# A change to a kernel

A Trainium2 kernel in Tile. Each change is traced through the code before it is run; then its result is given, and at the end why.

## The inputs

From the reference program:

~~~python
D_MODEL = 1024
BATCH = 1
SEQ = 512
DEPTH = 2
HEAD_DIM = 64
ATT_HEADS = 6
CONV_GROUPS = 4
RWKV_HEADS = 6
ATT_W = ATT_HEADS * HEAD_DIM
CONV_W = CONV_GROUPS * HEAD_DIM
RWKV_W = RWKV_HEADS * HEAD_DIM
D_MIX = ATT_W + CONV_W + RWKV_W
DIFF_HALF = HEAD_DIM // 2
CONV_K = 3
DECAY_LORA = 64
ICLR_LORA = 64
GATE_LORA = 128
RWKV_SPLITS = (RWKV_W, RWKV_W, RWKV_W, DECAY_LORA, ICLR_LORA, GATE_LORA)
RWKV_COLS = 3 * RWKV_W + DECAY_LORA + ICLR_LORA + GATE_LORA
N_IN = 3 * ATT_W + 3 * CONV_W + RWKV_COLS
D_FF = 4 * D_MODEL
Q_BLOCK = 128
NORM_EPS = 1e-6
GN_EPS = 64e-5
kernel_name = 'hymba_diffattn_shortconv_rwkv7'
_drawn_inputs = setup_inputs
def setup_inputs(seed: int = 0) -> dict:
    key = jax.random.key(seed)
    ks = iter(jax.random.split(key, 32))
    f32 = jnp.float32
    nrm = lambda shape, scale: jax.random.normal(next(ks), shape, f32) * scale
    uni = lambda shape: jax.random.uniform(next(ks), shape, f32)
    L = DEPTH
    return {
        'x': nrm((BATCH, SEQ, D_MODEL), 1.0),
        'norm_mix_g': 1.0 + nrm((L, D_MODEL), 0.02),
        'w_in': nrm((L, D_MODEL, N_IN), D_MODEL ** -0.5),
        'lam_q1': nrm((L, DIFF_HALF), 0.1),
        'lam_k1': nrm((L, DIFF_HALF), 0.1),
        'lam_q2': nrm((L, DIFF_HALF), 0.1),
        'lam_k2': nrm((L, DIFF_HALF), 0.1),
        'subln_g': 1.0 + nrm((L, HEAD_DIM), 0.02),
        'conv_w': nrm((L, CONV_K, CONV_W), CONV_K ** -0.5),
        'shift_mu': uni((L, RWKV_COLS)),
        'rwkv_w0': -6.0 + 5.0 * uni((L, RWKV_W)),
        'rwkv_w_up': nrm((L, DECAY_LORA, RWKV_W), 0.1 * DECAY_LORA ** -0.5),
        'rwkv_a0': nrm((L, RWKV_W), 0.1),
        'rwkv_a_up': nrm((L, ICLR_LORA, RWKV_W), 0.5 * ICLR_LORA ** -0.5),
        'rwkv_g_up': nrm((L, GATE_LORA, RWKV_W), GATE_LORA ** -0.5),
        'rwkv_k_k': 0.85 + nrm((L, RWKV_W), 0.02),
        'rwkv_k_a': 1.0 + nrm((L, RWKV_W), 0.02),
        'rwkv_r_k': nrm((L, RWKV_HEADS, HEAD_DIM), 0.1),
        'lnx_g': 1.0 + nrm((L, RWKV_W), 0.02),
        'lnx_b': nrm((L, RWKV_W), 0.02),
        'w_out': nrm((L, D_MIX, D_MODEL), D_MIX ** -0.5),
        'norm_mlp_g': 1.0 + nrm((L, D_MODEL), 0.02),
        'w_mlp_up': nrm((L, D_MODEL, D_FF), D_MODEL ** -0.5),
        'w_mlp_down': nrm((L, D_FF, D_MODEL), D_FF ** -0.5),
        'final_norm_g': 1.0 + nrm((D_MODEL,), 0.02),
    }
def setup_inputs(seed=0):
    import zlib
    import numpy as np
    out = dict(_drawn_inputs(seed))
    spreads = {}
    factors = {'lam_q1': 4.0,
     'subln_g': 4.887,
     'rwkv_w_up': 8.0,
     'rwkv_a0': 3.852,
     'rwkv_k_k': 5.642,
     'rwkv_k_a': 6.025,
     'lnx_g': 8.0,
     'lnx_b': 7.828,
     'final_norm_g': 2.87}
    for name, (base, spread) in spreads.items():
        noise = np.random.default_rng([zlib.crc32(name.encode()), seed]).standard_normal(out[name].shape)
        drawn = base * np.exp(spread * noise) if base else spread * noise
        out[name] = __import__('jax').numpy.asarray(drawn.astype(out[name].dtype))
    for name, factor in factors.items():
        out[name] = (out[name] * factor).astype(out[name].dtype)
    return out
~~~

## The kernel

This version passes the check below. Parts that the changes do not touch are left out, as marked.

~~~python
import math
from contextlib import ExitStack
import numpy as np
import concourse.bass as bass
import concourse.tile as tile
from concourse import mybir
from concourse._compat import with_exitstack
F32 = mybir.dt.float32
F32R = mybir.dt.float32r
BF16 = mybir.dt.bfloat16
I32 = mybir.dt.int32
AF = mybir.ActivationFunctionType
ALU = mybir.AluOpType
AX = mybir.AxisListType
PSUM = bass.MemoryType.PSUM
L = 2
D = 1024
S = 512
P = 128
NK = D // P
NB = S // P
C = 64
NCH = S // C
HD = 64
ATT_H = 6
EPS = 1e-6
GN_EPS = 64e-5
NG_IN = 26
NG_OUT = 8
NG_UP = 32
NG_DN = 32
K_ORD = (0, 5, 3, 1, 6, 4, 2, 7)
K_EARLY = 6
NG = NG_IN + NG_OUT + NG_UP + NG_DN
C_GMIX, C_GMLP, C_SUB, C_CONV, C_MU = 0, 8, 16, 17, 23
C_A0, C_KK, C_KA, C_RK, C_LG, C_LB = 34, 37, 40, 43, 46, 49
N_PRM = 52
K_ID, K_TRI, K_CENT, K_BONE, K_GM, K_LV = 0, 128, 256, 384, 512, 640
K_CAUS = K_LV + C
K_BO2 = K_CAUS + 128
N_CST = K_BO2 + 2
def _constants():
    c = np.zeros((P, N_CST), np.float32)
    i = np.arange(P)
    same = (i[:, None] // C) == (i[None, :] // C)
    c[:, K_ID:K_ID + P] = np.eye(P)
    c[:, K_TRI:K_TRI + P] = np.where(same & (i[:, None] <= i[None, :]), -math.exp(-0.5), 0.0)
    c[:, K_CENT:K_CENT + P] = np.eye(P) - np.where(same, 1.0 / HD, 0.0)
    c[:, K_BONE:K_BONE + P] = same
    s = (i % C)[:, None]
    t = np.arange(C)[None, :]
    c[:, K_GM:K_GM + C] = s < t
    c[:, K_GM + C:K_GM + 2 * C] = s <= t
    m = 16
    c[:, K_LV:K_LV + C] = (s // (2 * m) == t // (2 * m)) & ((s // m) % 2 == 0) & ((t // m) % 2 == 1)
    c[:, K_CAUS:K_CAUS + P] = np.where(i[None, :] <= i[:, None], 0.0, -3.0e38)
    c[:, K_BO2] = i < C
    c[:, K_BO2 + 1] = i >= C
    return c
@with_exitstack
def tile_trunk(ctx: ExitStack, tc: tile.TileContext, xT, wts, prm_d, cst_d, lora_d, gup_d, lam_d, fin_d, out):
    nc = tc.nc
    act, dve, pool, pe = nc.scalar, nc.vector, nc.gpsimd, nc.tensor
    cp = ctx.enter_context(tc.tile_pool(name="cp", bufs=1))
    wp = ctx.enter_context(tc.tile_pool(name="wp", bufs=2))
    ps = ctx.enter_context(tc.tile_pool(name="ps", bufs=2, space=PSUM))
    dp = ctx.enter_context(tc.tile_pool(name="dp", bufs=2, space=bass.MemoryType.DRAM))
    def psum(tag, bufs, name):
        return ps.tile([P, 512], F32, tag=tag, bufs=bufs, name=name)
    x = [cp.tile([P, S], F32, tag=f"x{j}", name=f"x{j}") for j in range(NK)]
# ... lines 71 to 73 left out
    prm = [cp.tile([P, N_PRM], F32, tag=f"prm{l}", name=f"prm{l}") for l in range(L)]
    for l in range(L):
        nc.scalar.dma_start(prm[l], prm_d[l])
    cst = cp.tile([P, N_CST], F32, tag="cst", name="cst")
    nc.scalar.dma_start(cst, cst_d)
    fin = cp.tile([P, NK], F32, tag="fin", name="fin")
    nc.scalar.dma_start(fin, fin_d)
    lamr = cp.tile([P, L, 2, 2, 32], F32, tag="lamr", name="lamr")
# ... lines 82 to 89 left out
    ones1 = cp.tile([P, 1], F32, tag="ones1", name="ones1")
    dve.memset(ones1, 1.0)
    idb = cp.tile([P, P], BF16, tag="idb", name="idb")
    dve.tensor_copy(idb, ident)
    causb = cp.tile([P, P], BF16, tag="causb", name="causb")
    dve.tensor_copy(causb, cst[:, K_CAUS:K_CAUS + P])
    drv = []
    for l in range(L):
        d = cp.tile([P, 16], F32, tag=f"drv{l}", name=f"drv{l}")
# ... lines 99 to 103 left out
    lpr = cp.tile([P, L, 2, 32], F32, tag="lpr", name="lpr")
    dve.tensor_tensor(lpr, lamr[:, :, :, 0, :], lamr[:, :, :, 1, :], ALU.mult)
    lsum = cp.tile([P, L, 2], F32, tag="lsum", name="lsum")
    dve.tensor_reduce(lsum, lpr, AX.X, ALU.add)
    lexp = cp.tile([P, L, 2], F32, tag="lexp", name="lexp")
    nlam = cp.tile([P, L], F32, tag="nlam", name="nlam")
    def lam_exp():
        act.activation(lexp.rearrange("p a b -> p (a b)"), lsum.rearrange("p a b -> p (a b)"), AF.Exp)
        for l in range(L):
            li = 0.8 - 0.6 * math.exp(-0.3 * l)
            dve.tensor_tensor(nlam[:, l:l + 1], lexp[:, l, 1:2], lexp[:, l, 0:1], ALU.subtract)
            dve.tensor_scalar(nlam[:, l:l + 1], nlam[:, l:l + 1], 1.0, -li, ALU.mult, ALU.add)
    def weights(g, k0=0, k1=NK):
        n = k1 - k0
        raw = wp.tile([P, NK, P], F32, tag="raw", bufs=2, name=f"raw{g}_{k0}")
        nc.sync.dma_start(raw[:, :n].rearrange("p k c -> p (k c)"), wts[g, :, k0 * P:k1 * P])
        hi = wp.tile([P, NK, P], F32R, tag="whi", bufs=2, name=f"whi{g}_{k0}")
        lo = wp.tile([P, NK, P], F32R, tag="wlo", bufs=2, name=f"wlo{g}_{k0}")
        act.copy(hi[:, :n], raw[:, :n])
        dve.tensor_tensor(lo[:, :n], raw[:, :n], hi[:, :n].bitcast(F32), ALU.subtract)
        return hi, lo
    def mm3(out_ps, w, acts, k0=0):
        hi, lo = w
        n = len(acts)
        for k, (ahi, alo) in enumerate(acts):
            pe.matmul(out_ps, hi[:, k], ahi, start=(k == 0), stop=False)
            pe.matmul(out_ps, hi[:, k], alo, start=False, stop=False)
            pe.matmul(out_ps, lo[:, k], ahi, start=False, stop=(k == n - 1))
    def rsqrt(y, xin, n, mul, add, mx=None):
        xx = cp.tile([P, 24], F32, tag="rsx", bufs=2, name="rsx")[:, :n]
        t = cp.tile([P, 24], F32, tag="rst", bufs=2, name="rst")[:, :n]
        if mx is None:
            dve.tensor_scalar(xx, xin, mul, add, ALU.mult, ALU.add)
        else:
            dve.tensor_scalar(xx, xin, mx, None, ALU.max)
        dve.tensor_scalar(t.bitcast(I32), xx.bitcast(I32), 1, None, ALU.logical_shift_right)
        dve.tensor_scalar(y.bitcast(I32), t.bitcast(I32), -1, 0x5F3759DF, ALU.mult, ALU.add)
        for _ in range(3):
            dve.tensor_tensor(t, y, y, ALU.mult)
            dve.scalar_tensor_tensor(t, t, -0.5, xx, ALU.mult, ALU.mult)
            dve.scalar_tensor_tensor(y, t, 1.5, y, ALU.add, ALU.mult)
    def act_split(hi, lo, src):
        act.copy(hi, src)
        dve.tensor_tensor(lo, src, hi.bitcast(F32), ALU.subtract)
    nrm = {}
    def norm_tile(j, key):
        sq = wp.tile([P, S], F32, tag="sq", bufs=2, name=f"sq{key}_{j}")
        act.activation(sq, x[j], AF.Square)
        if j == 0:
            acc = wp.tile([P, S], F32, tag="acc", bufs=1, name=f"acc{key}")
            nrm[key] = acc
            pool.tensor_copy(acc, sq)
        else:
            pool.tensor_tensor(nrm[key], nrm[key], sq, ALU.add)
    def norm_stat(key, square=False):
        acc = nrm[key]
        pt = psum("rp", 2, f"pss{key}")
        for b in range(NB):
            pe.matmul(pt[:, b:b + 1], acc[:, b * P:(b + 1) * P], ones1, start=True, stop=True)
        r = cp.tile([P, NB], F32, tag="rr", bufs=2, name=f"rr{key}")
        rsqrt(r, pt[:, :NB], NB, 1.0 / D, EPS)
        if square:
            dve.tensor_tensor(r, r, r, ALU.mult)
        rb = psum("rp", 2, f"prb{key}")
        for b in range(NB):
            pe.matmul(rb[:, b * P:(b + 1) * P], r[:, b:b + 1].to_broadcast([P, P]), ident, start=True, stop=True)
        rs = cp.tile([P, S], F32, tag="rs", bufs=1, name=f"rs{key}")
        act.copy(rs, rb)
        return rs
    def scaled(j, gcol, key):
        hi = cp.tile([P, S], F32R, tag=f"ahi{j}", name=f"ahi{key}_{j}")
        lo = cp.tile([P, S], F32R, tag=f"alo{j}", name=f"alo{key}_{j}")
        act.activation(hi, x[j], AF.Identity, scale=gcol)
        dve.scalar_tensor_tensor(lo, x[j], gcol, hi.bitcast(F32), ALU.mult, ALU.subtract)
        return hi, lo
    def head_stat(prod, key, tag, bufs):
        pt = psum(tag, bufs, f"phs{key}")
        for b in range(NB):
            pe.matmul(pt[:, 2 * b:2 * b + 2], prod[:, b * P:(b + 1) * P], bo2, start=True, stop=True)
        return pt[:, :2 * NB]
    def head_bcast(r, key, tag, bufs):
        rb = psum(tag, bufs, f"phb{key}")
        rw = cp.tile([P, 2 * NB, HD], F32, tag="rw" + tag, bufs=1, name=f"rw{key}")
        pool.tensor_copy(rw, r.unsqueeze(2).to_broadcast([P, 2 * NB, HD]))
        for b in range(NB):
            pe.transpose(rb[:, b * P:(b + 1) * P], rw[:, 2 * b:2 * b + 2].rearrange("p h f -> p (h f)"), ident)
        return rb
    for j in range(NK):
        norm_tile(j, "m0")
    acts = [scaled(j, prm[0][:, C_GMIX + j:C_GMIX + j + 1], "m0") for j in range(NK)]
    for l in range(L):
        pr = prm[l]
        dr = drv[l]
        wbase = l * NG
        key = f"m{l}"
        with ExitStack() as mx:
            mp = mx.enter_context(tc.tile_pool(name=f"mp{l}", bufs=1))
            lor = mp.tile([P, 2, 384], F32, tag="lor", name=f"lor{l}")
            nc.scalar.dma_start(lor, lora_d[l])
            gup = mp.tile([P, 384], F32, tag="gup", name=f"gup{l}")
            nc.scalar.dma_start(gup, gup_d[l])
            rs = None
            def proj(g, name):
                nonlocal rs
                pt = psum("mm", 2, f"pj{l}_{g}")
                mm3(pt, weights(wbase + g), acts)
                if rs is None:
                    rs = norm_stat(key)
                return pt
            def tmp(name, tag="tp", bufs=7):
                return mp.tile([P, S], F32, tag=tag, bufs=bufs, name=f"{name}_{l}")
            def shifted(g, n, out, name):
                pt = proj(g, name)
                p = mp.tile([P, S + 1], F32, tag="pe1", bufs=2, name=f"p{name}_{l}")
                dve.memset(p[:, 0:1], 0.0)
                dve.tensor_tensor(p[:, 1:], pt, rs, ALU.mult)
                d = tmp(f"d{name}")
                act.activation(d, p[:, 1:], AF.Identity, scale=dr[:, n:n + 1])
                dve.scalar_tensor_tensor(out, p[:, :S], pr[:, C_MU + n:C_MU + n + 1], d, ALU.mult, ALU.add)
                return out
            zwa = shifted(24, 9, mp.tile([P, S], F32, tag="zwa", name=f"zwa{l}"), "wa")
            th = mp.tile([C + 1, S], F32, tag="th", name=f"th{l}")
            act.activation(th[:C], zwa[:C], AF.Tanh)
            dve.memset(th[C:C + 1], 1.0)
            sg = mp.tile([P, NB, 384], F32, tag="sg", name=f"sg{l}")
            for b in range(NB):
                pw = psum("rp", 2, f"pw{l}_{b}")
                pe.matmul(pw[:, :384], th[:, b * P:(b + 1) * P], lor[:C + 1, 0], start=True, stop=True)
                act.activation(sg[:, b], pw[:, :384], AF.Sigmoid)
            av = []
            for t in range(3):
                pa = psum("rp", 2, f"pa{l}_{t}")
                pe.matmul(pa, lor[C:, 1, t * P:(t + 1) * P], zwa[C:], start=True, stop=True)
                a = mp.tile([P, S], F32, tag="av", bufs=3, name=f"av{l}_{t}")
# ... lines 238 to 240 left out
            sgd = mp.tile([P, S], F32, tag="sgd", name=f"sgd{l}")
# ... lines 242 to 244 left out
            x16 = mp.tile([P, NCH, C], F32, tag="x16", bufs=1, name=f"x16_{l}")
            pool.memset(x16, 0.0)
            mixed = [None] * NK
            def mix_out(j, src):
                hi = cp.tile([P, S], F32R, tag=f"ahi{j}", name=f"mhi{l}_{j}")
                lo = cp.tile([P, S], F32R, tag=f"alo{j}", name=f"mlo{l}_{j}")
                act_split(hi, lo, src)
                mixed[j] = (hi, lo)
            def rwkv_pair(t):
# ... lines 254 to 256 left out
                zvp = mp.tile([P, C + S], F32, tag="zv", bufs=1, name=f"zv{n}")
# ... lines 258 to 260 left out
                dx = mp.tile([P, NCH, C + 1], F32, tag="dx", name=f"dx{n}")
# ... lines 262 to 268 left out
                sq = tmp(f"ksq{t}")
# ... lines 270 to 272 left out
                rk = cp.tile([P, 2 * NB], F32, tag="rk", bufs=2, name=f"rk{n}")
# ... lines 274 to 287 left out
                bon = mp.tile([P, S], F32, tag="bon", bufs=1, name=f"bon{n}")
                dve.tensor_tensor(bon, pb, zv, ALU.mult)
                c3 = lambda ap: ap.rearrange("p (c s) -> p c s", s=C)
                wk = mp.tile([P, NCH, 2, 3, C], F32, tag="wk", bufs=1, name=f"wk{n}")
                bk = mp.tile([P, NCH, 2, C], F32, tag="bk", bufs=1, name=f"bk{n}")
# ... lines 293 to 298 left out
                vs = mp.tile([P, NCH, 2, HD], F32, tag="vs", bufs=1, name=f"vs{n}")
# ... lines 300 to 312 left out
                kb = mp.tile([P, NCH, P], F32, tag="kb", bufs=1, name=f"kb{n}")
# ... lines 314 to 319 left out
                nn = mp.tile([P, NCH, C], F32, tag="nn", bufs=1, name=f"nn{n}")
# ... lines 321 to 336 left out
                B = 16
                dn = dp.tile([2, 4, NCH, B, B], F32, tag="dn", bufs=2, name=f"dn{n}")
                for h in range(2):
                    for i in range(4):
                        b0 = h * C + i * B
                        nc.sync.dma_start(dn[h, i].rearrange("c r s -> r c s"), nn[b0:b0 + B, :, i * B:(i + 1) * B])
                nb = mp.tile([C, B, B], F32, tag="nb", bufs=1, name=f"nb{n}")
                nc.sync.dma_start(nb.rearrange("p r s -> p (r s)"), dn.rearrange("h i c r s -> (h i c) (r s)"))
                xb = mp.tile([C, B, B], F32, tag="xb", bufs=1, name=f"xb{n}")
                pool.memset(xb, 0.0)
                pool.memset(xb.rearrange("p r s -> p (r s)")[:, 0::B + 1], 1.0)
                for k in range(B - 1, 0, -1):
                    m = B - k
                    tt = mp.tile([C, B * B // 4], F32, tag="tt", bufs=1, name=f"tt{n}_{k}")
# ... lines 351 to 354 left out
                dx_ = dp.tile([2, 4, NCH, B, B], F32, tag="dx_", bufs=2, name=f"dxb{n}")
                nc.sync.dma_start(dx_.rearrange("h i c r s -> (h i c) (r s)"), xb.rearrange("p r s -> p (r s)"))
                for h in range(2):
                    for i in range(4):
                        b0 = h * C + i * B
                        nc.sync.dma_start(x16[b0:b0 + B, :, i * B:(i + 1) * B], dx_[h, i].rearrange("c r s -> r c s"))
                yield
                flat = lambda ap: ap.rearrange("p c s -> p (c s)")
                lv = cst[:, K_LV:K_LV + C].unsqueeze(1).to_broadcast([P, NCH, C])
                ee = mp.tile([P, NCH, C], F32, tag="ee", bufs=1, name=f"ee{n}")
                pool.tensor_tensor(ee, nn, lv, ALU.mult)
                yi = mp.tile([P, NCH, C], F32, tag="yi", bufs=1, name=f"yi{n}")
                dve.transpose(flat(yi), flat(x16))
                px = psum("rp", 2, f"px{n}")
                for c in range(NCH):
                    for h in range(2):
                        r = slice(h * C, (h + 1) * C)
                        pe.matmul(px[r, c * C:(c + 1) * C], ee[r, c], yi[r, c], start=True, stop=True)
                rt = mp.tile([P, NCH, C], F32, tag="rt", bufs=1, name=f"rt{n}")
# ... lines 374 to 379 left out
                xi = mp.tile([P, NCH, C], F32, tag="xi", bufs=1, name=f"xi{n}")
                dve.tensor_tensor(xi, c3(px2), x16, ALU.add)
                yj = mp.tile([P, NCH, C], F32, tag="yi", bufs=1, name=f"yj{n}")
                dve.transpose(flat(yj), flat(xi))
                px = psum("rp", 2, f"pz{n}")
                H = C // 2
# ... lines 386 to 389 left out
                rt2 = mp.tile([P, NCH, H], F32, tag="rt2", bufs=1, name=f"rt2{n}")
# ... lines 391 to 401 left out
                py = psum("yy", 1, f"pyy{n}")
                RO = [(slice(0, C), slice(C, P)), (slice(C, P), slice(0, C))]
                for c in range(NCH):
# ... lines 405 to 408 left out
                    u = mp.tile([P, HD], F32, tag="u", bufs=2, name=f"u{n}_{c}")
                    dve.tensor_copy(u, pu[:, 0:C])
                    dcol = dx[:, c, C:C + 1]
                    if c:
                        sd = mp.tile([P, HD], F32, tag="sd", bufs=2, name=f"sd{n}_{c}")
                        for h, (r, o) in enumerate(RO):
                            pe.matmul(py[r, c * C:(c + 1) * C], vs[r, c, h], wk[r, c, h, 2], start=True, stop=False)
                            if c < NCH - 1:
                                pool.tensor_scalar(sd[r], vs[r, c, h], dcol[r], None, ALU.mult)
# ... lines 418 to 432 left out
                y = tmp(f"y{t}", "ty", 3)
# ... lines 434 to 436 left out
                ysq = tmp(f"ysq{t}", "ty", 3)
                act.activation(ysq, pc, AF.Square)
                yc = tmp(f"yc{t}", "ty", 3)
                act.activation(yc, pc, AF.Identity, scale=pr[:, C_LG + t:C_LG + t + 1])
                st = head_stat(ysq, f"y{n}", "rc", 1)
                ry = cp.tile([P, 2 * NB], F32, tag="ry", bufs=2, name=f"ry{n}")
                rsqrt(ry, st, 2 * NB, 1.0 / HD, GN_EPS)
                rb = head_bcast(ry, f"y{n}", "rc", 1)
                yn = tmp(f"yn{t}", "ty", 3)
                dve.tensor_tensor(yn, yc, rb, ALU.mult)
                yo = tmp(f"yo{t}", "ty", 3)
                dve.scalar_tensor_tensor(yo, yn, pr[:, C_LB + t:C_LB + t + 1], bon, ALU.add, ALU.add)
                pgt = psum("rc", 1, f"pgt{n}")
                pe.matmul(pgt, gup[:, t * P:(t + 1) * P], sgd, start=True, stop=True)
                ym = tmp(f"ym{t}", "ty", 3)
                dve.tensor_tensor(ym, yo, pgt, ALU.mult)
                mix_out(5 + t, ym)
            def conv(i):
                pc_ = proj(11 + i, f"c{i}")
                cc = tmp(f"cc{i}", "tc", 3)
                dve.tensor_tensor(cc, pc_, rs, ALU.mult)
                pu_ = proj(13 + i, f"u{i}")
                uu = tmp(f"uu{i}", "tc", 3)
                dve.tensor_tensor(uu, pu_, rs, ALU.mult)
                z = mp.tile([P, S + 2], F32, tag="cz", bufs=1, name=f"cz{l}_{i}")
                dve.memset(z[:, 0:2], 0.0)
                pool.tensor_tensor(z[:, 2:], cc, uu, ALU.mult)
                pb_ = proj(9 + i, f"b{i}")
                bg = tmp(f"bg{i}", "tc", 3)
                dve.tensor_tensor(bg, pb_, rs, ALU.mult)
                tap = lambda j: pr[:, C_CONV + 2 * j + i:C_CONV + 2 * j + i + 1]
                y0 = tmp(f"cy{i}", "tc", 3)
                act.activation(y0, z[:, 0:S], AF.Identity, scale=tap(0))
                y1 = tmp(f"cya{i}", "tc", 3)
                dve.scalar_tensor_tensor(y1, z[:, 1:S + 1], tap(1), y0, ALU.mult, ALU.add)
                y2 = tmp(f"cyb{i}", "tc", 3)
                dve.scalar_tensor_tensor(y2, z[:, 2:S + 2], tap(2), y1, ALU.mult, ALU.add)
                y3 = tmp(f"cyc{i}", "tc", 3)
                pool.tensor_tensor(y3, y2, bg, ALU.mult)
                mix_out(3 + i, y3)
            def att_pair(t):
                n = f"{l}_{t}"
                pq = proj(t, f"q{t}")
                q = mp.tile([P, S], F32, tag="q", bufs=1, name=f"q{n}")
                dve.scalar_tensor_tensor(q, pq, 32 ** -0.5, rs, ALU.mult, ALU.mult)
                pk = proj(3 + t, f"kk{t}")
                k = mp.tile([P, S], F32, tag="k", bufs=1, name=f"k{n}")
# ... lines 484 to 487 left out
                v = mp.tile([P, NB, P], F32, tag="v", bufs=1, name=f"v{n}")
# ... lines 489 to 493 left out
                pTs = []
                koff = (0, 4, 7, 9)
                for h in range(2):
                    pT = mp.tile([P, 10, P], F32, tag="pT", bufs=2, name=f"pT{n}_{h}")
                    pTs.append(pT)
                    for b in range(NB):
                        nk = (b + 1) * P
                        pp = []
                        sm = mp.tile([P, 4], F32, tag="sm4", bufs=4, name=f"sm{n}_{h}_{b}")
                        for e in range(2):
# ... lines 504 to 507 left out
                            mxx = mp.tile([P, 1], F32, tag="mx", bufs=4, name=f"mx{n}_{h}_{b}_{e}")
                            dve.tensor_reduce(mxx, sc[:, :nk], AX.X, ALU.max, negate=True)
                            p_ = mp.tile([P, S], F32, tag="pp", bufs=3, name=f"pp{n}_{h}_{b}_{e}")
# ... lines 511 to 522 left out
                po = psum("at", 2, f"po{n}")
                for h in range(2):
                    r = slice(h * C, (h + 1) * C)
                    for kk in range(NB):
                        pe.matmul(po[r, kk * P:], v[:, kk, r],
                                  pTs[h][:, koff[kk]:koff[kk] + NB - kk].rearrange("p b q -> p (b q)"),
                                  start=(kk == 0), stop=(kk == NB - 1))
                osq = tmp(f"osq{t}", "ta", 2)
                act.activation(osq, po, AF.Square)
                os_ = tmp(f"os{t}", "ta", 2)
                act.activation(os_, po, AF.Identity, scale=dr[:, 14:15])
                st = head_stat(osq, f"o{n}", "at", 2)
                ro = cp.tile([P, 2 * NB], F32, tag="ro", bufs=2, name=f"ro{n}")
                rsqrt(ro, st, 2 * NB, 1.0 / HD, EPS)
                rb = head_bcast(ro, f"o{n}", "at", 2)
                om = tmp(f"om{t}", "ta", 2)
                dve.tensor_tensor(om, os_, rb, ALU.mult)
                mix_out(t, om)
            def out_proj(k0, k1, js):
                for j in js:
                    pt = psum("mm", 2, f"po{l}_{j}_{k0}")
                    mm3(pt, weights(wbase + NG_IN + j, k0, k1), [mixed[k] for k in K_ORD[k0:k1]])
                    dve.tensor_tensor(x[j], pt, x[j], ALU.add)
                    if k1 == NK:
                        norm_tile(j, f"f{l}")
            for t in range(3):
                rw, at = rwkv_pair(t), att_pair(t)
                next(rw)
                next(at)
                if t < 2:
                    conv(t)
                else:
                    out_proj(0, K_EARLY, range(4))
                for _ in rw:
                    pass
                for _ in at:
                    pass
            out_proj(0, K_EARLY, range(4, 8))
            out_proj(K_EARLY, NK, range(NK))
        key = f"f{l}"
        acts = [scaled(j, pr[:, C_GMLP + j:C_GMLP + j + 1], key) for j in range(NK)]
        with ExitStack() as mx:
            fp = mx.enter_context(tc.tile_pool(name=f"fp{l}", bufs=1))
            RING = 10
            mids = {}
            rs2 = None
            def up(i):
                pt = psum("mm", 2, f"up{l}_{i}")
                mm3(pt, weights(wbase + NG_IN + NG_OUT + i), acts)
                r = fp.tile([P, S], F32, tag="r", bufs=2, name=f"r{l}_{i}")
                act.activation(r, pt, AF.Relu)
                m = fp.tile([P, S], F32, tag="m", bufs=2, name=f"m{l}_{i}")
                dve.tensor_tensor(m, pt, r, ALU.mult)
                hi = fp.tile([P, S], F32R, tag="mh", bufs=RING, name=f"mh{l}_{i}")
                lo = fp.tile([P, S], F32R, tag="ml", bufs=RING, name=f"ml{l}_{i}")
                act.copy(hi, m)
                pool.tensor_tensor(lo, m, hi.bitcast(F32), ALU.subtract)
                mids[i] = (hi, lo)
            done = 0
            for g in range(4):
# ... lines 583 to 587 left out
                for j in range(NK):
                    pt = psum("mm", 2, f"dn{l}_{g}_{j}")
                    mm3(pt, weights(wbase + NG_IN + NG_OUT + NG_UP + 8 * g + j), [mids[8 * g + k] for k in range(8)])
                    dd = fp.tile([P, S], F32, tag="dd", bufs=3, name=f"dd{l}_{g}_{j}")
# ... lines 592 to 599 left out
    for j in range(NK):
        o = wp.tile([P, S], F32, tag="sq", bufs=2, name=f"ob{j}")
        dve.scalar_tensor_tensor(o, x[j], fin[:, j:j + 1], rs, ALU.mult, ALU.mult)
        nc.sync.dma_start(ov[j], o)
def _cols(v):
    return np.ascontiguousarray(v.reshape(-1, P).T)
def _layout(inputs):
    a = {k: np.asarray(v) for k, v in inputs.items()}
    xT = np.ascontiguousarray(a["x"].reshape(S, D).T)
    def groups(w):
        k, n = w.shape
        return w.reshape(k // P, P, n // P, P).transpose(2, 1, 0, 3)
# ... lines 612 to 624 left out
    for l in range(L):
        prm[l, :, C_GMIX:C_GMIX + 8] = _cols(a["norm_mix_g"][l])
        prm[l, :, C_GMLP:C_GMLP + 8] = _cols(a["norm_mlp_g"][l])
        prm[l, :, C_SUB] = np.tile(a["subln_g"][l], 2)
# ... lines 629 to 649 left out
def kernel(**inputs):
    import concourse.bacc as _bacc
    from concourse.bass_utils import run_bass_kernel_spmd as _run
    arrays = _layout(inputs)
    nc = _bacc.Bacc("TRN2", target_bir_lowering=False, num_devices=1, dynamic_dma_scratch_size=1024)
    args = [nc.dram_tensor(n, a.shape, mybir.dt.from_np(a.dtype), kind="ExternalInput").ap() for n, a in arrays.items()]
    args.append(nc.dram_tensor("outT", (D, S), F32, kind="ExternalOutput").ap())
    with tile.TileContext(nc) as tc:
        tile_trunk(tc, *args)
    r = _run(nc, [arrays], core_ids=[0])
    got = r.results[0]["outT"]
    return np.ascontiguousarray(got.T).reshape(1, S, D)
~~~

## The check

Each version is built for the chip and then run in the instruction-level simulator with its race detector on. The run must end, and the outputs must be finite and agree with the reference within bounds. A version can fail by a data race, a semaphore race, a deadlock, NaN or inf, wrong values, a read of memory that it has not written, or a refusal by the build. The simulator fills memory that was never written with NaN and refuses most reads of bytes that still belong to an earlier tile. Tile gives a tile its slot at its first write; tiles of one tag take their slots in the order in which the code first writes them, while other ready work may be reordered; a deadlock over slots is found when the kernel is built.

## Change 1, to the kernel above

~~~diff
--- before.py
+++ after.py
@@ -31,12 +31,15 @@
 NG_DN = 32
 K_ORD = (0, 5, 3, 1, 6, 4, 2, 7)
 K_EARLY = 6
+INV_LAG = 0
+ORDER = "R0 A0 C0 R0 R1 A0 R0 A1 C1 R1 R2 A1 R1 A2 O0 O2 R2 A2 O4 O6 R2"
 NG = NG_IN + NG_OUT + NG_UP + NG_DN
 C_GMIX, C_GMLP, C_SUB, C_CONV, C_MU = 0, 8, 16, 17, 23
 C_A0, C_KK, C_KA, C_RK, C_LG, C_LB = 34, 37, 40, 43, 46, 49
 N_PRM = 52
 K_ID, K_TRI, K_CENT, K_BONE, K_GM, K_LV = 0, 128, 256, 384, 512, 640
-K_CAUS = K_LV + C
+K_M16 = K_LV + C
+K_CAUS = K_M16 + C
 K_BO2 = K_CAUS + 128
 N_CST = K_BO2 + 2
 def _constants():
@@ -53,6 +56,7 @@
     c[:, K_GM + C:K_GM + 2 * C] = s <= t
     m = 16
     c[:, K_LV:K_LV + C] = (s // (2 * m) == t // (2 * m)) & ((s // m) % 2 == 0) & ((t // m) % 2 == 1)
+    c[:, K_M16:K_M16 + C] = s // m == t // m
     c[:, K_CAUS:K_CAUS + P] = np.where(i[None, :] <= i[:, None], 0.0, -3.0e38)
     c[:, K_BO2] = i < C
     c[:, K_BO2 + 1] = i >= C
@@ -113,22 +117,26 @@
             li = 0.8 - 0.6 * math.exp(-0.3 * l)
             dve.tensor_tensor(nlam[:, l:l + 1], lexp[:, l, 1:2], lexp[:, l, 0:1], ALU.subtract)
             dve.tensor_scalar(nlam[:, l:l + 1], nlam[:, l:l + 1], 1.0, -li, ALU.mult, ALU.add)
+    WB = 3
     def weights(g, k0=0, k1=NK):
-        n = k1 - k0
-        raw = wp.tile([P, NK, P], F32, tag="raw", bufs=2, name=f"raw{g}_{k0}")
-        nc.sync.dma_start(raw[:, :n].rearrange("p k c -> p (k c)"), wts[g, :, k0 * P:k1 * P])
-        hi = wp.tile([P, NK, P], F32R, tag="whi", bufs=2, name=f"whi{g}_{k0}")
-        lo = wp.tile([P, NK, P], F32R, tag="wlo", bufs=2, name=f"wlo{g}_{k0}")
-        act.copy(hi[:, :n], raw[:, :n])
-        dve.tensor_tensor(lo[:, :n], raw[:, :n], hi[:, :n].bitcast(F32), ALU.subtract)
-        return hi, lo
-    def mm3(out_ps, w, acts, k0=0):
-        hi, lo = w
+        for a in range(k0, k1, 4):
+            n = min(4, k1 - a)
+            raw = wp.tile([P, 4, P], F32, tag="raw", bufs=WB, name=f"raw{g}_{a}")
+            nc.sync.dma_start(raw[:, :n].rearrange("p k c -> p (k c)"), wts[g, :, a * P:(a + n) * P])
+            hi = wp.tile([P, 4, P], F32R, tag="whi", bufs=WB, name=f"whi{g}_{a}")
+            lo = wp.tile([P, 4, P], F32R, tag="wlo", bufs=WB, name=f"wlo{g}_{a}")
+            act.copy(hi[:, :n], raw[:, :n])
+            dve.tensor_tensor(lo[:, :n], raw[:, :n], hi[:, :n].bitcast(F32), ALU.subtract)
+            for k in range(n):
+                yield hi[:, k], lo[:, k]
+    last_mm = []
+    def mm3(out_ps, w, acts):
         n = len(acts)
-        for k, (ahi, alo) in enumerate(acts):
-            pe.matmul(out_ps, hi[:, k], ahi, start=(k == 0), stop=False)
-            pe.matmul(out_ps, hi[:, k], alo, start=False, stop=False)
-            pe.matmul(out_ps, lo[:, k], ahi, start=False, stop=(k == n - 1))
+        for k, ((whi, wlo), (ahi, alo)) in enumerate(zip(w, acts)):
+            pe.matmul(out_ps, whi, ahi, start=(k == 0), stop=False)
+            pe.matmul(out_ps, whi, alo, start=False, stop=False)
+            ins = pe.matmul(out_ps, wlo, ahi, start=False, stop=(k == n - 1))
+            last_mm.append(ins.ins)
     def rsqrt(y, xin, n, mul, add, mx=None):
         xx = cp.tile([P, 24], F32, tag="rsx", bufs=2, name="rsx")[:, :n]
         t = cp.tile([P, 24], F32, tag="rst", bufs=2, name="rst")[:, :n]
@@ -183,8 +191,8 @@
         return pt[:, :2 * NB]
     def head_bcast(r, key, tag, bufs):
         rb = psum(tag, bufs, f"phb{key}")
-        rw = cp.tile([P, 2 * NB, HD], F32, tag="rw" + tag, bufs=1, name=f"rw{key}")
-        pool.tensor_copy(rw, r.unsqueeze(2).to_broadcast([P, 2 * NB, HD]))
+        rw = cp.tile([P, 2 * NB, HD], F32, tag="rw", bufs=2, name=f"rw{key}")
+        act.copy(rw, r.unsqueeze(2).to_broadcast([P, 2 * NB, HD]))
         for b in range(NB):
             pe.transpose(rb[:, b * P:(b + 1) * P], rw[:, 2 * b:2 * b + 2].rearrange("p h f -> p (h f)"), ident)
         return rb
@@ -198,7 +206,7 @@
         key = f"m{l}"
         with ExitStack() as mx:
             mp = mx.enter_context(tc.tile_pool(name=f"mp{l}", bufs=1))
-            lor = mp.tile([P, 2, 384], F32, tag="lor", name=f"lor{l}")
+            lor = mp.tile([P, 2, 384], F32, tag="pT", bufs=1, name=f"lor{l}")
             nc.scalar.dma_start(lor, lora_d[l])
             gup = mp.tile([P, 384], F32, tag="gup", name=f"gup{l}")
             nc.scalar.dma_start(gup, gup_d[l])
@@ -221,14 +229,14 @@
                 act.activation(d, p[:, 1:], AF.Identity, scale=dr[:, n:n + 1])
                 dve.scalar_tensor_tensor(out, p[:, :S], pr[:, C_MU + n:C_MU + n + 1], d, ALU.mult, ALU.add)
                 return out
-            zwa = shifted(24, 9, mp.tile([P, S], F32, tag="zwa", name=f"zwa{l}"), "wa")
-            th = mp.tile([C + 1, S], F32, tag="th", name=f"th{l}")
+            zwa = shifted(24, 9, tmp("zwa"), "wa")
+            th = tmp("th")
             act.activation(th[:C], zwa[:C], AF.Tanh)
             dve.memset(th[C:C + 1], 1.0)
             sg = mp.tile([P, NB, 384], F32, tag="sg", name=f"sg{l}")
             for b in range(NB):
                 pw = psum("rp", 2, f"pw{l}_{b}")
-                pe.matmul(pw[:, :384], th[:, b * P:(b + 1) * P], lor[:C + 1, 0], start=True, stop=True)
+                pe.matmul(pw[:, :384], th[:C + 1, b * P:(b + 1) * P], lor[:C + 1, 0], start=True, stop=True)
                 act.activation(sg[:, b], pw[:, :384], AF.Sigmoid)
             av = []
             for t in range(3):
@@ -242,8 +250,6 @@
             act.activation(sgd, zg, AF.Sigmoid)
             if l == 0:
                 lam_exp()
-            x16 = mp.tile([P, NCH, C], F32, tag="x16", bufs=1, name=f"x16_{l}")
-            pool.memset(x16, 0.0)
             mixed = [None] * NK
             def mix_out(j, src):
                 hi = cp.tile([P, S], F32R, tag=f"ahi{j}", name=f"mhi{l}_{j}")
@@ -266,6 +272,8 @@
                 dve.memset(dx[:, :, 0:1], 1.0)
                 act.activation(dx[:, :, 1:], pl.rearrange("p (c s) -> p c s", s=C), AF.Exp)
                 act.activation(di, pl, AF.Exp, scale=-1.0)
+                dc = mp.tile([P, NCH], F32, tag="dc", bufs=2, name=f"dc{n}")
+                pool.tensor_copy(dc, dx[:, :, C])
                 sq = tmp(f"ksq{t}")
                 kcol = pr[:, C_KK + t:C_KK + t + 1]
                 act.activation(sq, zk, AF.Square, scale=kcol)
@@ -285,10 +293,10 @@
                 dve.scalar_tensor_tensor(pd, zr, pr[:, C_RK + t:C_RK + t + 1], k2, ALU.mult, ALU.mult)
                 pb = psum("rp", 2, f"pb{n}")
                 pe.matmul(pb, bone, pd, start=True, stop=True)
-                bon = mp.tile([P, S], F32, tag="bon", bufs=1, name=f"bon{n}")
+                bon = mp.tile([P, S], F32, tag="bon", bufs=2, name=f"bon{n}")
                 dve.tensor_tensor(bon, pb, zv, ALU.mult)
                 c3 = lambda ap: ap.rearrange("p (c s) -> p c s", s=C)
-                wk = mp.tile([P, NCH, 2, 3, C], F32, tag="wk", bufs=1, name=f"wk{n}")
+                wk = mp.tile([P, NCH, 2, 3, C], F32, tag="wk", bufs=2, name=f"wk{n}")
                 bk = mp.tile([P, NCH, 2, C], F32, tag="bk", bufs=1, name=f"bk{n}")
                 for h in range(2):
                     r = slice(h * C, (h + 1) * C)
@@ -296,7 +304,7 @@
                     pool.tensor_tensor(wk[r, :, h, 2], c3(zr)[r], dx[r, :, 1:], ALU.mult)
                     pool.tensor_tensor(bk[r, :, h], c3(bb)[r], c3(di)[r], ALU.mult)
                     dve.tensor_tensor(bk[r, :, 1 - h], c3(k2)[r], c3(di)[r], ALU.mult)
-                vs = mp.tile([P, NCH, 2, HD], F32, tag="vs", bufs=1, name=f"vs{n}")
+                vs = mp.tile([P, NCH, 2, HD], F32, tag="vs", bufs=2, name=f"vs{n}")
                 pv = psum("rp", 2, f"pv{n}")
                 pv2 = psum("rp", 2, f"pw2{n}")
                 for b in range(NB):
@@ -310,7 +318,7 @@
                 pv3 = psum("rp", 2, f"pw3{n}")
                 pe.transpose(pv3[:C, :P], zvp[:, C + 7 * C:], ident)
                 act.copy(vs[:C, 7, 1], pv3[:C, HD:P])
-                kb = mp.tile([P, NCH, P], F32, tag="kb", bufs=1, name=f"kb{n}")
+                kb = mp.tile([P, NCH, P], F32, tag="kb", bufs=2, name=f"kb{n}")
                 for q in range(2):
                     pk = psum("rp", 2, f"pk{n}_{q}")
                     for i in range(4):
@@ -335,13 +343,15 @@
                         dve.tensor_tensor(wk[:, cs, h, 1], g4[:, :, 1],
                                           gmask[:, C:].unsqueeze(1).to_broadcast([P, 4, C]), ALU.mult)
                 B = 16
-                dn = dp.tile([2, 4, NCH, B, B], F32, tag="dn", bufs=2, name=f"dn{n}")
-                for h in range(2):
-                    for i in range(4):
-                        b0 = h * C + i * B
-                        nc.sync.dma_start(dn[h, i].rearrange("c r s -> r c s"), nn[b0:b0 + B, :, i * B:(i + 1) * B])
+                m16 = cst[:, K_M16:K_M16 + C]
+                nm = mp.tile([P, NCH, C], F32, tag="ee", bufs=1, name=f"nm{n}")
+                pool.tensor_tensor(nm, nn, m16.unsqueeze(1).to_broadcast([P, NCH, C]), ALU.mult)
+                nd = mp.tile([P, NCH, B], F32, tag="nd", bufs=1, name=f"nd{n}")
+                dve.tensor_reduce(nd, nm.rearrange("p c (i s) -> p c s i", s=B), AX.X, ALU.add)
+                dn = dp.tile([NCH, P, B], F32, tag="dn", bufs=2, name=f"dn{n}")
+                nc.sync.dma_start(dn.rearrange("c p s -> p c s"), nd)
                 nb = mp.tile([C, B, B], F32, tag="nb", bufs=1, name=f"nb{n}")
-                nc.sync.dma_start(nb.rearrange("p r s -> p (r s)"), dn.rearrange("h i c r s -> (h i c) (r s)"))
+                nc.sync.dma_start(nb, dn.rearrange("c (i r) s -> (c i) r s", r=B))
                 xb = mp.tile([C, B, B], F32, tag="xb", bufs=1, name=f"xb{n}")
                 pool.memset(xb, 0.0)
                 pool.memset(xb.rearrange("p r s -> p (r s)")[:, 0::B + 1], 1.0)
@@ -352,13 +362,16 @@
                     pool.tensor_tensor(t3, nb[:, :k, k:k + 1].to_broadcast([C, k, m]),
                                        xb[:, k:k + 1, k:].to_broadcast([C, k, m]), ALU.mult)
                     pool.tensor_tensor(xb[:, :k, k:], xb[:, :k, k:], t3, ALU.add)
-                dx_ = dp.tile([2, 4, NCH, B, B], F32, tag="dx_", bufs=2, name=f"dxb{n}")
-                nc.sync.dma_start(dx_.rearrange("h i c r s -> (h i c) (r s)"), xb.rearrange("p r s -> p (r s)"))
-                for h in range(2):
-                    for i in range(4):
-                        b0 = h * C + i * B
-                        nc.sync.dma_start(x16[b0:b0 + B, :, i * B:(i + 1) * B], dx_[h, i].rearrange("c r s -> r c s"))
+                dm = dp.tile([NCH, P, B], F32, tag="dm", bufs=2, name=f"dm{n}")
+                nc.sync.dma_start(dm.rearrange("c (i r) s -> (c i) r s", r=B), xb)
+                xd = mp.tile([P, NCH, B], F32, tag="xd", bufs=1, name=f"xd{n}")
+                nc.sync.dma_start(xd, dm.rearrange("c p s -> p c s"))
                 yield
+                x16 = mp.tile([P, NCH, C], F32, tag="x16", bufs=1, name=f"x16_{n}")
+                dve.tensor_tensor(x16.rearrange("p c (i s) -> p c i s", s=B),
+                                  xd.unsqueeze(2).to_broadcast([P, NCH, C // B, B]),
+                                  m16.rearrange("p (i s) -> p i s", s=B).unsqueeze(1).to_broadcast([P, NCH, C // B, B]),
+                                  ALU.mult)
                 flat = lambda ap: ap.rearrange("p c s -> p (c s)")
                 lv = cst[:, K_LV:K_LV + C].unsqueeze(1).to_broadcast([P, NCH, C])
                 ee = mp.tile([P, NCH, C], F32, tag="ee", bufs=1, name=f"ee{n}")
@@ -366,10 +379,11 @@
                 yi = mp.tile([P, NCH, C], F32, tag="yi", bufs=1, name=f"yi{n}")
                 dve.transpose(flat(yi), flat(x16))
                 px = psum("rp", 2, f"px{n}")
-                for c in range(NCH):
-                    for h in range(2):
-                        r = slice(h * C, (h + 1) * C)
-                        pe.matmul(px[r, c * C:(c + 1) * C], ee[r, c], yi[r, c], start=True, stop=True)
+                with tc.issue_after(last_mm[-1 - INV_LAG]):
+                    for c in range(NCH):
+                        for h in range(2):
+                            r = slice(h * C, (h + 1) * C)
+                            pe.matmul(px[r, c * C:(c + 1) * C], ee[r, c], yi[r, c], start=True, stop=True)
                 rt = mp.tile([P, NCH, C], F32, tag="rt", bufs=1, name=f"rt{n}")
                 act.copy(rt, c3(px))
                 px2 = psum("rp", 2, f"py{n}")
@@ -387,7 +401,7 @@
                     for h in range(2):
                         u0, u1 = slice(h * C, h * C + H), slice(h * C + H, (h + 1) * C)
                         pe.matmul(px[u1, c * H:(c + 1) * H], nn[u0, c, H:], yj[u0, c, :H], start=True, stop=True)
-                rt2 = mp.tile([P, NCH, H], F32, tag="rt2", bufs=1, name=f"rt2{n}")
+                rt2 = mp.tile([P, NCH, H], F32, tag="rt", bufs=1, name=f"rt2{n}")
                 for h in range(2):
                     u1 = slice(h * C + H, (h + 1) * C)
                     act.copy(rt2[u1], px[u1, :NCH * H].rearrange("p (c s) -> p c s", s=H))
@@ -399,6 +413,7 @@
                 for h in range(2):
                     u0 = slice(h * C, h * C + H)
                     act.copy(xi[u0, :, H:], px2[u0, :NCH * H].rearrange("p (c s) -> p c s", s=H))
+                yield
                 py = psum("yy", 1, f"pyy{n}")
                 RO = [(slice(0, C), slice(C, P)), (slice(C, P), slice(0, C))]
                 for c in range(NCH):
@@ -408,13 +423,17 @@
                         pe.matmul(pu[r, 0:C], wk[q, c, h, 0], vs[q, c, h], start=True, stop=True)
                     u = mp.tile([P, HD], F32, tag="u", bufs=2, name=f"u{n}_{c}")
                     dve.tensor_copy(u, pu[:, 0:C])
-                    dcol = dx[:, c, C:C + 1]
+                    dcol = dc[:, c:c + 1]
+                    if 0 < c < NCH - 1:
+                        sd = mp.tile([P, HD], F32, tag="sd", bufs=2, name=f"sd{n}_{c}")
                     if c:
-                        sd = mp.tile([P, HD], F32, tag="sd", bufs=2, name=f"sd{n}_{c}")
                         for h, (r, o) in enumerate(RO):
                             pe.matmul(py[r, c * C:(c + 1) * C], vs[r, c, h], wk[r, c, h, 2], start=True, stop=False)
                             if c < NCH - 1:
-                                pool.tensor_scalar(sd[r], vs[r, c, h], dcol[r], None, ALU.mult)
+                                if h == 0:
+                                    dve.tensor_scalar(sd[r], vs[r, c, h], dcol[r], None, ALU.mult)
+                                else:
+                                    act.activation(sd[r], vs[r, c, h], AF.Identity, scale=dcol[r])
                     for h, (r, o) in enumerate(RO):
                         pe.matmul(pu[r, C:2 * C], xi[r, c], u[r], start=True, stop=True)
                     dve.tensor_copy(vs[:C, c, 0], pu[:C, C:2 * C])
@@ -430,50 +449,44 @@
                                                          ALU.mult, ALU.add)
                     for h, (r, o) in enumerate(RO):
                         pe.matmul(py[r, c * C:(c + 1) * C], vs[:, c, h], wk[:, c, h, 1], start=(c == 0), stop=True)
-                y = tmp(f"y{t}", "ty", 3)
+                y = tmp(f"y{t}", "ty", 2)
                 act.copy(y, py)
                 pc = psum("rc", 1, f"pc{n}")
                 pe.matmul(pc, cent, y, start=True, stop=True)
-                ysq = tmp(f"ysq{t}", "ty", 3)
+                ysq = tmp(f"ysq{t}", "ty", 2)
                 act.activation(ysq, pc, AF.Square)
-                yc = tmp(f"yc{t}", "ty", 3)
+                yc = tmp(f"yc{t}", "ty", 2)
                 act.activation(yc, pc, AF.Identity, scale=pr[:, C_LG + t:C_LG + t + 1])
                 st = head_stat(ysq, f"y{n}", "rc", 1)
                 ry = cp.tile([P, 2 * NB], F32, tag="ry", bufs=2, name=f"ry{n}")
                 rsqrt(ry, st, 2 * NB, 1.0 / HD, GN_EPS)
                 rb = head_bcast(ry, f"y{n}", "rc", 1)
-                yn = tmp(f"yn{t}", "ty", 3)
-                dve.tensor_tensor(yn, yc, rb, ALU.mult)
-                yo = tmp(f"yo{t}", "ty", 3)
-                dve.scalar_tensor_tensor(yo, yn, pr[:, C_LB + t:C_LB + t + 1], bon, ALU.add, ALU.add)
+                dve.tensor_tensor(yc, yc, rb, ALU.mult)
+                dve.scalar_tensor_tensor(yc, yc, pr[:, C_LB + t:C_LB + t + 1], bon, ALU.add, ALU.add)
                 pgt = psum("rc", 1, f"pgt{n}")
                 pe.matmul(pgt, gup[:, t * P:(t + 1) * P], sgd, start=True, stop=True)
-                ym = tmp(f"ym{t}", "ty", 3)
-                dve.tensor_tensor(ym, yo, pgt, ALU.mult)
-                mix_out(5 + t, ym)
+                dve.tensor_tensor(yc, yc, pgt, ALU.mult)
+                mix_out(5 + t, yc)
             def conv(i):
                 pc_ = proj(11 + i, f"c{i}")
-                cc = tmp(f"cc{i}", "tc", 3)
+                cc = tmp(f"cc{i}", "tc", 2)
                 dve.tensor_tensor(cc, pc_, rs, ALU.mult)
                 pu_ = proj(13 + i, f"u{i}")
-                uu = tmp(f"uu{i}", "tc", 3)
+                uu = tmp(f"uu{i}", "tc", 2)
                 dve.tensor_tensor(uu, pu_, rs, ALU.mult)
                 z = mp.tile([P, S + 2], F32, tag="cz", bufs=1, name=f"cz{l}_{i}")
                 dve.memset(z[:, 0:2], 0.0)
                 pool.tensor_tensor(z[:, 2:], cc, uu, ALU.mult)
                 pb_ = proj(9 + i, f"b{i}")
-                bg = tmp(f"bg{i}", "tc", 3)
+                bg = tmp(f"bg{i}", "tc", 2)
                 dve.tensor_tensor(bg, pb_, rs, ALU.mult)
                 tap = lambda j: pr[:, C_CONV + 2 * j + i:C_CONV + 2 * j + i + 1]
-                y0 = tmp(f"cy{i}", "tc", 3)
+                y0 = tmp(f"cy{i}", "tc", 2)
                 act.activation(y0, z[:, 0:S], AF.Identity, scale=tap(0))
-                y1 = tmp(f"cya{i}", "tc", 3)
-                dve.scalar_tensor_tensor(y1, z[:, 1:S + 1], tap(1), y0, ALU.mult, ALU.add)
-                y2 = tmp(f"cyb{i}", "tc", 3)
-                dve.scalar_tensor_tensor(y2, z[:, 2:S + 2], tap(2), y1, ALU.mult, ALU.add)
-                y3 = tmp(f"cyc{i}", "tc", 3)
-                pool.tensor_tensor(y3, y2, bg, ALU.mult)
-                mix_out(3 + i, y3)
+                dve.scalar_tensor_tensor(y0, z[:, 1:S + 1], tap(1), y0, ALU.mult, ALU.add)
+                dve.scalar_tensor_tensor(y0, z[:, 2:S + 2], tap(2), y0, ALU.mult, ALU.add)
+                pool.tensor_tensor(y0, y0, bg, ALU.mult)
+                mix_out(3 + i, y0)
             def att_pair(t):
                 n = f"{l}_{t}"
                 pq = proj(t, f"q{t}")
@@ -491,11 +504,11 @@
                     pe.transpose(pt[:, b * P:(b + 1) * P], vf[:, b * P:(b + 1) * P], ident)
                 act.copy(v, pt.rearrange("p (b f) -> p b f", f=P))
                 yield
-                pTs = []
+                osq = tmp(f"osq{t}", "ta", 2)
+                os_ = tmp(f"os{t}", "ta", 2)
                 koff = (0, 4, 7, 9)
                 for h in range(2):
-                    pT = mp.tile([P, 10, P], F32, tag="pT", bufs=2, name=f"pT{n}_{h}")
-                    pTs.append(pT)
+                    pT = mp.tile([P, 10, P], F32, tag="pT", bufs=1, name=f"pT{n}_{h}")
                     for b in range(NB):
                         nk = (b + 1) * P
                         pp = []
@@ -520,17 +533,14 @@
                             pe.transpose(ptt[:, kk * P:(kk + 1) * P], pp[0][:, kk * P:(kk + 1) * P], ident)
                         for kk in range(b + 1):
                             act.copy(pT[:, koff[kk] + b - kk], ptt[:, kk * P:(kk + 1) * P])
-                po = psum("at", 2, f"po{n}")
-                for h in range(2):
+                    po = psum("at", 2, f"po{n}_{h}")
                     r = slice(h * C, (h + 1) * C)
                     for kk in range(NB):
                         pe.matmul(po[r, kk * P:], v[:, kk, r],
-                                  pTs[h][:, koff[kk]:koff[kk] + NB - kk].rearrange("p b q -> p (b q)"),
+                                  pT[:, koff[kk]:koff[kk] + NB - kk].rearrange("p b q -> p (b q)"),
                                   start=(kk == 0), stop=(kk == NB - 1))
-                osq = tmp(f"osq{t}", "ta", 2)
-                act.activation(osq, po, AF.Square)
-                os_ = tmp(f"os{t}", "ta", 2)
-                act.activation(os_, po, AF.Identity, scale=dr[:, 14:15])
+                    act.activation(osq[r], po[r], AF.Square)
+                    act.activation(os_[r], po[r], AF.Identity, scale=dr[r, 14:15])
                 st = head_stat(osq, f"o{n}", "at", 2)
                 ro = cp.tile([P, 2 * NB], F32, tag="ro", bufs=2, name=f"ro{n}")
                 rsqrt(ro, st, 2 * NB, 1.0 / HD, EPS)
@@ -545,19 +555,17 @@
                     dve.tensor_tensor(x[j], pt, x[j], ALU.add)
                     if k1 == NK:
                         norm_tile(j, f"f{l}")
-            for t in range(3):
-                rw, at = rwkv_pair(t), att_pair(t)
-                next(rw)
-                next(at)
-                if t < 2:
-                    conv(t)
-                else:
-                    out_proj(0, K_EARLY, range(4))
-                for _ in rw:
-                    pass
-                for _ in at:
-                    pass
-            out_proj(0, K_EARLY, range(4, 8))
+            rw, at = [rwkv_pair(t) for t in range(3)], [att_pair(t) for t in range(3)]
+            for step in ORDER.split():
+                n = int(step[1:])
+                if step[0] == "R":
+                    next(rw[n], None)
+                elif step[0] == "A":
+                    next(at[n], None)
+                elif step[0] == "C":
+                    conv(n)
+                elif step[0] == "O":
+                    out_proj(0, K_EARLY, range(n, n + 2))
             out_proj(K_EARLY, NK, range(NK))
         key = f"f{l}"
         acts = [scaled(j, pr[:, C_GMLP + j:C_GMLP + j + 1], key) for j in range(NK)]
~~~

### Trace

1. Hunks in order.
   - Constants: `K_M16` (64 columns) is inserted and `K_CAUS`, `K_BO2`, `N_CST` move by 64. `INV_LAG` and `ORDER` are new.
   - `weights` becomes a generator of 4-column chunks (tags `raw`, `whi`, `wlo`, three slots). `mm3` zips it with `acts` and records `last_mm`.
   - `head_bcast`: one tag `rw`, two slots, written by ScalarE.
   - `lor` moves to tag `pT`; `zwa` and `th` move to `tp`.
   - `x16` is no longer zeroed once. `dc` is new. `bon`, `wk`, `vs`, `kb` get two slots.
   - Block extraction: `nm` (tag `ee`), `nd`, `dn`, `nb`, `dm`, `xd`, then `x16` by mask.
   - `px` matmuls go under `issue_after`; `rt2` shares tag `rt`; there is a second `yield`.
   - `sd` products move to VectorE and ScalarE.
   - `ty` and `tc` go from 3 slots to 2, with in-place chains.
   - Attention: `pT` has one slot, `po` is per head, `osq` and `os_` are written by halves.
   - The driver loop follows `ORDER`.

2. Constants. `c[:, K_M16:K_M16 + C] = s // m == t // m` writes columns 704 to 767, and `K_CAUS` becomes 768. The printed readers use the names, so they move together. `bo2` is bound in unseen lines.

3. `weights` and `mm3`. Does the generator yield one pair per act? For 0..8 the chunks are 4 and 4; for 0..6 they are 4 and 2; for 6..8 one chunk of 2. That is 8, 6 and 2 pairs, against 8, 6 and 2 acts. `start` is set at k = 0 only and `stop` at the last k. A chunk's slot frees after its matmuls, so three slots keep turning.

4. Block extraction. Does the reduction give the diagonal block? For partition p in block i, the mask keeps t in block i, and summing over the four column blocks leaves those 16 values in `nd[p, c, :]`. `dn` is (c, p, s). Reading it as `"c (i r) s -> (c i) r s"` gives c·i = 8·8 = 64 partitions, strides 2048 and 256, which merge. `dm` is written by the inverse map and `xd` read back by p. `x16` gets every element, zeros off the block included, so the removed memset is covered. VectorE operands have three free dimensions and lie in SBUF.

5. `ORDER` against single-slot tiles. R has three stages. R1's first stage follows R0's second, so `nn`, `xd`, `ee` are finished with. R0's third stage runs after R1's first, and reads `wk`, `vs`, `kb`, `bon`, `dc`, all with two slots. `xi` is rewritten by R1's second stage, which comes after R0's third. `dcol` now comes from `dc`. The printed reads are consistent; the hidden lines of the chunk loop are not judged.

6. `lor` in tag `pT`. Its matmuls precede any attention `pT`, so the slot frees. `th[:C + 1]` has both of its parts written. `tp` holds `zwa` and `th` only until the `pw` and `pa` matmuls are done.

7. `mixed` against `ORDER`. The early six are blocks 0, 5, 3, 1, 6, 4. Before O0, the steps A0 (second), R0 (third), C0, A1 (second), R1 (third) and C1 have been traced. Every entry is set.

8. Smaller slot counts. Which tiles live long? `mix_out(j, src)` writes `hi` in `tag=f"ahi{j}"`, pool `cp`, one slot. `scaled` put the current `acts[j]` in that same tag. Every `proj` reads all eight `acts` through `mm3(pt, weights(wbase + g), acts)`. So `mhi` for block 3, requested in `conv(0)`, gets its slot only after the last projection of the layer, which is the `v` projection in A2's first step. Until then `act.copy(hi, src)` has not run and its source stays live.

9. The source in `conv(0)` is now `y0`, by `mix_out(3 + i, y0)`, tag `tc`, `bufs` 2. By hand, in first-write order: `cc0` takes slot A and `uu0` slot B; `z` reads both and frees them; `bg0` takes one and `y0` the other; `pool.tensor_tensor(y0, y0, bg, ALU.mult)` frees `bg0`. One `tc` slot remains held by `y0` of `conv(0)` until A2's projections are done.

10. `conv(1)`, step C1. `cc1` takes the one free slot, and its PSUM tile is evacuated. `uu1` needs another while `cc1` is still live, because `pool.tensor_tensor(z[:, 2:], cc, uu, ALU.mult)` reads both. The two slots are held by `y0` of `conv(0)` and by `cc1`, so `uu1` cannot be written.

11. Can the remaining projections go on without it? `pu_ = proj(14)` sits in tag `mm`, two banks, and is released only by the `uu1` write. `pb_ = proj(10)` takes the other bank, and its reader `bg1` is behind `uu1` in tag `tc`. Both `mm` banks are then held. After C1, `ORDER` still has R2's first stage and A2's first step, whose `proj` calls take `psum("mm", 2, ...)` after these in the tag's order. They cannot start.

12. The cycle: `uu1` waits for `y0` of `conv(0)`; `y0` waits for the copy into `mhi` 3; that waits for the release of `acts[3]`; that waits for the R2 and A2 projections; those wait for an `mm` bank; the banks wait for `uu1` and `bg1`. Does reordering of ready work break it? First writes within `mm` and within `tc` keep code order, and no other link can run early. With three `tc` slots in the starting version, `y3` of `conv(0)`, `cc1` and `uu1` fit together, then `bg1` reused a freed slot, so both banks emptied and the projections went on. The count of two removes that.

13. `ty` and `ta`. `yc` of R0 is likewise held, so R1's `ysq` waits, but that blocks only `rc` and `yy`, not `mm`. In attention `om` of pair 0 holds a `ta` slot, so `os_` of pair 1 waits and keeps a `po` bank of `at`. Part of `att_pair` is left out, so whether this closes a loop as well is not decided here.

14. `issue_after(last_mm[-1 - INV_LAG])` takes the last matmul already traced, so it adds a backward edge only. `sd` is declared for 0 < c < 7 and written only there among the printed lines. Neither is a link of the cycle in step 12.

15. Weighing. The block map and the stage overlap hold on the printed lines. The slot cycle through `tc`, `ahi3` and `mm` depends on printed lines alone and arises on every schedule. It is met when the kernel is built, before any value is computed. The forecast is a deadlock over slots.

Verdict before the run: it deadlocks (chance of passing: 5 in 100).

### Result

The version deadlocked.

~~~text
DeadlockException: Deadlock detected!
Tile mhi0_3_897 (needed by I-899, InstTensorCopy from kernel.py::154) is waiting for a slot of tag 'ahi3' of pool 'cp' (bufs=1); all of that tag's slots are held by ahim0_3_149.
Tile pv2_0_2217 (needed by I-2218, InstMemset from kernel.py::226) is waiting for a slot of tag 'pe1' of pool 'mp0' (bufs=2); all of that tag's slots are held by pk2_0_2128, pr2_0_2172.
Tile mhi0_0_1555 (needed by I-1557, InstTensorCopy from kernel.py::154) is waiting for a slot of tag 'ahi0' of pool 'cp' (bufs=1); all of that tag's slots are held by ahim0_0_137.
Tile mhi0_5_1748 (needed by I-1750, InstTensorCopy from kernel.py::154) is waiting for a slot of tag 'ahi5' of pool 'cp' (bufs=1); all of that tag's slots are held by ahim0_5_157.
Tile uu1_0_1952 (needed by I-1953, InstTensorTensor from kernel.py::476) is waiting for a slot of tag 'tc' of pool 'mp0' (bufs=2); all of that tag's slots are held by cc1_0_1913, cy0_0_892.
Tile whi17_4_2156 (needed by I-2158, InstTensorCopy from kernel.py::128) is waiting for a slot of tag 'whi' of pool 'wp' (bufs=3); all of that tag's slots are held by whi17_0_2138, whi20_0_2094, whi20_4_2112.
Tile pj0_20_2091 (needed by I-2098, InstMatmult from kernel.py::136) is waiting for a slot of tag 'mm' of pool 'ps' (bufs=2); all of that tag's slots are held by pj0_10_1957, pj0_14_1915.
Tile raw2_0_2857 (needed by I-2858, InstDMACopy from kernel.py::125) is waiting for a slot of tag 'raw' of pool 'wp' (bufs=3); all of that tag's slots are held by raw17_4_2154, raw23_0_2181, raw23_4_2199.
Tile os1_0_2413 (needed by I-2521, InstActivation from kernel.py::543) is waiting for a slot of tag 'ta' of pool 'mp0' (bufs=2); all of that tag's slots are held by om0_0_1553, osq1_0_2412.
Tile phsy0_1_2820 (needed by I-2821, InstMatmult from kernel.py::190) is waiting for a slot of tag 'rc' of pool 'ps' (bufs=1); all of that tag's slots are held by pc0_1_2814.
[cut]
~~~

## Trying a fix

Steps 9 to 12 found it: `uu1_0_1952` lacks a `tc` slot (`cc1_0_1913`, `cy0_0_892`), so `pj0_14_1915` and `pj0_10_1957` fill `mm`, and `ahi3` stays with `ahim0_3_149`. `conv(1)` must empty all three banks with one slot; building `cc` in `z` does that without a third.

~~~diff
--- before.py
+++ after.py
@@ -470,12 +470,11 @@
             def conv(i):
                 pc_ = proj(11 + i, f"c{i}")
-                cc = tmp(f"cc{i}", "tc", 2)
-                dve.tensor_tensor(cc, pc_, rs, ALU.mult)
+                z = mp.tile([P, S + 2], F32, tag="cz", bufs=1, name=f"cz{l}_{i}")
+                dve.memset(z[:, 0:2], 0.0)
+                dve.tensor_tensor(z[:, 2:], pc_, rs, ALU.mult)
                 pu_ = proj(13 + i, f"u{i}")
                 uu = tmp(f"uu{i}", "tc", 2)
                 dve.tensor_tensor(uu, pu_, rs, ALU.mult)
-                z = mp.tile([P, S + 2], F32, tag="cz", bufs=1, name=f"cz{l}_{i}")
-                dve.memset(z[:, 0:2], 0.0)
-                pool.tensor_tensor(z[:, 2:], cc, uu, ALU.mult)
+                pool.tensor_tensor(z[:, 2:], z[:, 2:], uu, ALU.mult)
                 pb_ = proj(9 + i, f"b{i}")
                 bg = tmp(f"bg{i}", "tc", 2)
~~~

With `y0` of `conv(0)` held, `uu1` and then `bg1` use the other `tc` slot in turn, so every `mm` bank empties; only `y0` of `conv(1)` waits, and it holds no bank. `z` is free by then, and no space is added. The risk is `ta`: `os1` waits on `om0`, so both heads' `po` may hold `at`. The printed order suggests that A2's projections still run, but hidden attention lines and the values remain untested. Chance of passing: 77 in 100.

The patched version passed the check.

The run confirms that building `cc` in `z` cures the build's deadlock, with values within bounds; the patched version was not run on a chip. "All three banks" is wrong: `mm` has two, and three projection tiles pass through them. The forecast on A2 rested on left-out lines; the pass bears out that `ta` closes no loop. `y0` of `conv(1)` still waits for a slot. A third `tc` slot is another place to try, at more space; it was not run.

## Why change 1 failed

The deciding rule is that a tile gets its slot at its first write, in code order within its tag, so a result that waits for a late reader takes a slot from the next call. It comes from the section on the check and the message. In the starting kernel the third `tc` slot absorbed the waiting result, so a call still had two slots to turn over.

On a chip. The build stops while the instructions are being ordered, so no program exists and nothing reaches a chip.

The trace in hindsight. Steps 8 to 12 decided it.

One step is false. Step 13 says "R1's `ysq` waits": R1's `y` frees its slot after the `pc` matmul, so `ysq` gets one and `yc` waits. It also says this blocks "only `rc` and `yy`": R1's `act.copy(y, py)` releases `yy`. The message shows `rc` held by `pc0_1`.

Step 13's doubt about `ta` is settled by the run: in the failing version `os1` does wait on `om0` and `osq1`, but the patched version leaves `om` in `ta` and `yc` in `ty`, each with two slots, and passes. Neither wait closes a loop without the one through `tc`. The last use of `acts`, in step 8, rests on left-out lines of `att_pair`.

To carry over. When a change shrinks a tag in which a result waits for a later reader, find when that result's reader can get its own slot. If that waits for later work, count the remaining slots against what the next call holds at once, and follow the PSUM banks left unread.
